# A change to a kernel

A Trainium2 kernel in raw Bass. Each change is traced through the code before it is run; then its result is given, and at the end why.

## The inputs

From the reference program:

~~~python
D_MODEL = 1024
BATCH = 1
SEQ = 512
DEPTH = 2
GRID_W = 64
CTX_LEN = 256
HEAD_DIM = 64
ROPE_THETA = 10000.0
EPS = 1e-6
Q_BLOCK = 128
A_Q_HEADS = 8
A_KV_HEADS = 2
A_WIDTH = A_Q_HEADS * HEAD_DIM
A_KV_WIDTH = A_KV_HEADS * HEAD_DIM
B_WIDTH = D_MODEL // 2
B_WINDOWS = (2, 4, 8, 16)
B_GROUPS = len(B_WINDOWS)
B_GROUP_W = B_WIDTH // B_GROUPS
EVEN_IN = A_WIDTH + 2 * A_KV_WIDTH + B_WIDTH
EVEN_MIX = A_WIDTH + B_WIDTH
C_Q_HEADS = 16
C_KV_HEADS = 4
C_WIDTH = C_Q_HEADS * HEAD_DIM
C_KV_WIDTH = C_KV_HEADS * HEAD_DIM
ODD_IN = C_WIDTH + 2 * C_KV_WIDTH
WINDOW = 128
N_SIDE = WINDOW // Q_BLOCK
BAND_BLOCKS = 2 * N_SIDE + 1
BAND_LEN = BAND_BLOCKS * Q_BLOCK
FFN_HIDDEN = int(math.ceil(8 * D_MODEL / 3 / 256)) * 256
N_EVEN = (DEPTH + 1) // 2
N_ODD = DEPTH // 2
DEPTH_2 = 1
CHUNK = 64
LEFT_CHUNKS = 8
BAND = (LEFT_CHUNKS + 1) * CHUNK
ATT_HEADS = 8
ATT_HEAD_DIM = 64
ATT_WIDTH = ATT_HEADS * ATT_HEAD_DIM
MAX_REL = 128
LRU_WIDTH = D_MODEL
LRU_BLOCKS = 16
N_SUB = 3
def setup_inputs(seed=0):
    out = dict(first_inputs(seed))
    for name, value in second_inputs(seed + 1).items():
        if name != "x":
            out[name + "_2"] = value
    return out
def setup_inputs(seed=0):
    import zlib
    import numpy as np
    out = dict(_drawn_inputs(seed))
    spreads = {}
    factors = {'g_pre_mix': 2.855,
     'g_post_ffn': 2.748,
     'we_q_gain': 8.0,
     'we_k_gain': 8.0,
     'wo_sink': 64.0,
     'norm_pre_2': 2.729,
     'norm_post_2': 3.616,
     'rel_bias_2': 3.744,
     'conv_b_2': 4.348,
     'lru_ba_2': 38.666,
     'lru_bx_2': 26.462}
    for name, (base, spread) in spreads.items():
        noise = np.random.default_rng([zlib.crc32(name.encode()), seed]).standard_normal(out[name].shape)
        drawn = base * np.exp(spread * noise) if base else spread * noise
        out[name] = __import__('jax').numpy.asarray(drawn.astype(out[name].dtype))
    for name, factor in factors.items():
        out[name] = (out[name] * factor).astype(out[name].dtype)
    return out
~~~

## The kernel

This version passes the check below. Parts that the changes do not touch are left out, as marked.

~~~python
from contextlib import ExitStack
import numpy as np
import concourse.bass as bass
from concourse import mybir
F32 = mybir.dt.float32
F32R = mybir.dt.float32r
ACT = mybir.ActivationFunctionType
ALU = mybir.AluOpType
AX = mybir.AxisListType
P = 128
D = 1024
KC = D // P
S, C = 512, 256
T = S + C
# ... lines 15 to 17 left out
FH = 2816
# ... lines 19 to 25 left out
RING = 4
BLK = 8 * P
POOL_W = (2, 4, 8, 16)
PAD = 16
UCOLS = PAD + S + 2 * PAD + C + PAD
ROT = [(i + 16) % 32 for i in range(32)]
STAGES = [("l0_in", 10), ("l0_pool", 1), ("l0_out", 8), ("l0_ffn", FFN_BLOCKS),
# ... lines 33 to 41 left out
MOD_FIRST, MOD_PE, MOD_IN, MOD_OUT, MOD_TAIL, MOD_LATE, MOD_LAST = 16, 20, 26, 42, 88, 98, 138
SCALES_AHEAD = 2
FIRST_SEMS = 4
MOD_RING = 2
# ... lines 46 to 50 left out
CONSTS = [("ident", [P]), ("blkones", [P]), ("cos", [S]), ("sin", [S]),
# ... lines 52 to 63 left out
def before(name, kind=""):
# ... lines 65 to 68 left out
def write_program(nc, A, ctx):
# ... lines 70 to 76 left out
    XC, Y, HID = MIX, MIX + KC * C * 4, MIX + KC * C * 4 + KC * T * 4
    H = HID + 8 * T * 4
    HSPARE = H + 2 * KC * S * 4
    WHL = H + 2 * KC * T * 4
    RAW = WHL + 2 * RING * BLK * 4
    MODRAW = RAW + RING * BLK * 4
    SCR = MODRAW + RING * BLK * 4
    CONST = SCR + 15360
    cursor = [CONST]
    def at(name, cols, off, dt=F32):
        return nc.alloc_sbuf_tensor_at(name, [P] + cols, dt, offset=off)
# ... lines 88 to 93 left out
    h_hi, h_lo = at("h_hi", [KC, T], H, F32R), at("h_lo", [KC, T], H + KC * T * 4, F32R)
    n_hi, n_lo = at("n_hi", [KC, S], H, F32R), at("n_lo", [KC, S], H + KC * S * 4, F32R)
    y = at("y", [KC, T], Y)
# ... lines 97 to 115 left out
    (ident, blkones, cos, sin, bmod, gpre, gpost, qk_gain, pool_scale, edges, sinks, relc, conv_w,
# ... lines 117 to 122 left out
    rms_t = const("rms_t", [T // 32])
# ... lines 124 to 126 left out
    vec_g = const("vec_g", [3, KC, 2])
    eps_col, root_col = const("eps_col", [1]), const("root_col", [1])
    negm, rsum, rinv = (const(n, [4]) for n in ("negm", "rsum", "rinv"))
    assert cursor[0] <= nc.sbuf_usable_end, (cursor[0], nc.sbuf_usable_end)
    nsq, tn = at("nsq", [2, T], SCR), at("tn", [2, T], SCR + 8 * T)
    n_rstd = at("n_rstd", [T], SCR + 16 * T)
# ... lines 133 to 138 stand in the diff
    def turned_buffers(tag, n):
        return at(f"{tag}_pt_hi", [2, n], RAW + 4 * BLK, F32R), at(f"{tag}_pt_lo", [2, n], RAW + 4 * BLK + 8 * n, F32R)
    wide_pt, narrow_pt = turned_buffers("wide", T), turned_buffers("narrow", S)
    def mixer_buffers(tag, off, nq, tq, nk, tk, nv, wv):
        out = []
        for n, cols in (("q", [nq, tq]), ("k", [nk, tk]), ("v", [nv, wv])):
            for part in ("hi", "lo"):
# ... lines 146 to 148 left out
    l0_qkv, _off = mixer_buffers("l0", Y, 4, T, 1, T, 6, P)
    d_f = at("d_f", [4, T], _off)
    dump_in = at("dump_in", [BLK], Y + 40 * T)
    l0_qs = [at("l0_qs0", [2, T], SCR + 8 * T, F32R), at("l0_qs1", [2, T], MODRAW, F32R)]
    assert _off + 16 * T == H
    l1_qkv, _off = mixer_buffers("l1", XC, 8, S, 2, T, 6, 2 * P)
# ... lines 155 to 159 left out
    mask_raw = at("mask_raw", [P], SCR + 4096)
    mask, ident_r = at("mask", [P], SCR + 6144, F32R), at("ident_r", [P], SCR + 6656, F32R)
    o_hi, o_lo = at("o_hi", [4, S], HSPARE, F32R), at("o_lo", [4, S], HSPARE + 16 * S, F32R)
    ps = ctx.enter_context(nc.psum_tensor("ps", [P, 8, 512], F32))
# ... lines 164 to 166 left out
    w_used = sem("w_used")
# ... lines 168 to 170 left out
    mod_ops, pe_mods = sem("mod_ops"), sem("pe_mods")
# ... lines 172 to 190 left out
    def split_hi(act, c, d=0):
        if c >= NBLK:
            return
        act.wait_ge(raw_landed[c % RING], 16 * (c // RING + 1) + 4 * d)
        if c >= RING:
            act.wait_ge(w_used, c - RING + 1 + d)
        nc.scalar.activation(w_hi[:, c % RING, :], raw[:, c % RING, :], ACT.Copy).then_inc(hi_ready, 1)
    def split_lo(pool, c, d=0):
        if c >= NBLK:
            return
        pool.wait_ge(hi_ready, c + 1 + d)
        nc.gpsimd.tensor_tensor(w_lo[:, c % RING, :], raw[:, c % RING, :], w_hi[:, c % RING, :].bitcast(F32),
                                ALU.subtract).then_inc(lo_ready, 1)
# ... lines 204 to 212 left out
    def tiles(c):
        s = c % RING
        return [(w_hi[:, s, k * P:(k + 1) * P], w_lo[:, s, k * P:(k + 1) * P]) for k in range(8)]
    def product(w, x, outs, first, last):
        for i, (a, b) in enumerate(((0, 0), (0, 1), (1, 0))):
            for out, off, n in outs:
                mm = nc.tensor.matmul(out, w[a], x[b][:, off:off + n], start=first and i == 0, stop=last and i == 2)
        return mm
    def project(x_hi, x_lo, c, outs):
        for k, w in enumerate(tiles(c)):
            mm = product(w, (x_hi[:, k, :], x_lo[:, k, :]), outs, k == 0, k == 7)
        return mm
    def project_first(pe, x_hi, x_lo, c, outs, h_base, shared=()):
        pe.wait_ge(lo_ready, c + 2)
        for k in range(KC):
            pe.wait_ge(h_ready, h_base + k + 1)
            for b in range(2):
                mm = product(tiles(c + b)[k], (x_hi[:, k, :], x_lo[:, k, :]), outs[b], k == 0, k == 7)
                if k == KC - 1 and (b == 0 or not shared):
                    mm.then_inc(w_used, 1)
        if shared:
            project(x_hi, x_lo, c + 1, shared).then_inc(w_used, 1)
    def mods_of(c):
        tail = 2 * (KC + MOD_TAIL - MOD_FIRST - (MOD_IN - MOD_PE))
        if c < MOD_PE:
            return 2 * (KC + c - MOD_FIRST), 2
        return (tail - 2 * (MOD_TAIL - c), 2) if c < MOD_TAIL else (tail + c - MOD_TAIL, 1)
    def load_mod(sp, c, i=0, n=0):
        ops, each = mods_of(c)
        slot, turn = (c - MOD_FIRST) % MOD_RING, (c - MOD_FIRST) // MOD_RING
        if MOD_PE + MOD_RING <= c < MOD_IN + MOD_RING:
            sp.wait_ge(pe_mods, c - MOD_PE - MOD_RING + 1)
        elif MOD_PE <= c < MOD_IN:
            sp.wait_ge(mod_ops, 2 * (KC + c - MOD_FIRST - MOD_RING + 1))
        elif turn > 0:
# ... lines 248 to 250 left out
    def mod_block(dve, c, outs, where, i=0, n=0, only=None):
        ops, each = mods_of(c)
        slot, turn = (c - MOD_FIRST) % MOD_RING, (c - MOD_FIRST) // MOD_RING
        dve.wait_ge(mod_landed[slot], 16 * (turn + 1) + i * (n // MOD_RING * 16))
# ... lines 255 to 258 left out
    def pe_mod(pe, c, out):
        slot, turn = (c - MOD_FIRST) % MOD_RING, (c - MOD_FIRST) // MOD_RING
        pe.wait_ge(mod_landed[slot], 16 * (turn + 1))
# ... lines 262 to 264 left out
    def pe_mods_out(dve, i):
        c = L0_PE_MODS[i]
        dve.wait_ge(pe_mods, c - MOD_PE + 2)
        sums = l0_mod_place(i).rearrange("p (k m) -> p m k", m=2)
        for m in range(2):
            ins = nc.vector.tensor_copy(modv_a[m][:, c:c + 2], sums[:, m, :])
        link(dve, ins)
# ... lines 272 to 374 left out
        for (off, n), bank in zip(segs(2), banks):
# ... lines 376 to 413 left out
        bank = sum_bank(name, 0)
# ... lines 415 to 492 left out
        return dict(hi=at(tag + "hi", [2, n], HID, F32R), lo=at(tag + "lo", [2, n], HID + 8 * n, F32R),
                    silu=at(tag + "silu", [2, n], HID + 16 * n))
# ... lines 495 to 515 left out
    def ffn_pe(pe, f):
        hid_ready, out_ready, out_free = (sem(f["name"] + s) for s in ("_hid_ready", "_out_ready", "_out_free"))
        ns = len(f["segs"])
        def in_block(c, d, bank, buf):
            pe.wait_ge(lo_ready, c + 1 + d)
            project(f["x"][0], f["x"][1], c, [(bank(buf, si), off, n) for si, (off, n) in enumerate(f["segs"])]
                    ).then_inc(w_used, 1)
        first = [[(bank(0, si), off, n) for si, (off, n) in enumerate(f["segs"])] for bank in (gate_bank, up_bank)]
        project_first(pe, f["x"][0], f["x"][1], f["c0"], [first[0], first[1][:1]], f["h_base"], first[1][1:])
        def step(c, d, group, last):
# ... lines 526 to 539 left out
                    mm = product(tiles(oa + b)[n], (f["hi"][:, b, :], f["lo"][:, b, :]),
                                 [(out_bank(f, n, si, last), off, w) for si, (off, w) in enumerate(f["segs"])], b == 0, b == 1)
# ... lines 542 to 557 left out
            mm.then_inc(w_used, 2)
        ffn_groups(pe, f, step)
    def ffn_silu(act, f, c, d, buf):
        for si, (off, n) in enumerate(f["segs"]):
            act.wait_ge(w_used, c + 1 + si + d)
            nc.scalar.activation(f["silu"][:, buf, off:off + n], gate_bank(buf, si), ACT.Silu
                                 ).then_inc(sem(f["name"] + "_silu"), 1)
    def ffn_hidden_hi(act, f, m, md, out_c, out_d):
        ns = len(f["segs"])
        if out_c is not None:
            act.wait_ge(w_used, out_c + out_d)
# ... lines 569 to 572 left out
    def ffn_act(act, f):
        c0 = f["c0"]
# ... lines 575 to 578 left out
        def step(c, d, group, last):
# ... lines 580 to 582 left out
            split_hi(act, c + RING + 1, d)
            ffn_hidden_hi(act, f, 2 * g + 1, 2 * gd, c, d)
            if not last:
                split_hi(act, c + RING + 2, d)
                ffn_silu(act, f, c + 2, d, 0)
                split_hi(act, c + RING + 3, d)
                split_hi(act, c + RING + 4, d)
                split_hi(act, c + RING + 5, d)
# ... lines 591 to 595 left out
    def ffn_mult(dve, f, m, md, c, d):
        ns = len(f["segs"])
        dve.wait_ge(w_used, c + 2 + d)
        for si, (off, n) in enumerate(f["segs"]):
# ... lines 600 to 602 left out
    def ffn_hidden_lo(dve, f, m, md):
        ns = len(f["segs"])
        for si, (off, n) in enumerate(f["segs"]):
            dve.wait_ge(sem(f["name"] + "_hid_hi"), ns * m + si + 1 + ns * md)
            ins = nc.vector.tensor_tensor(f["lo"][:, m % 2, off:off + n], up_bank(m % 2, si),
                                          f["hi"][:, m % 2, off:off + n].bitcast(F32), ALU.subtract)
        ins.then_inc(sem(f["name"] + "_hid_ready"), 1)
    def ffn_dve(dve, f):
# ... lines 611 to 626 left out
        def step(c, d, group, last):
# ... lines 628 to 634 left out
            for n in range(KC):
                if n < KC - 1:
                    dve.wait_ge(out_ready, (KC - 1) * g + n + 1 + (KC - 1) * gd)
                else:
                    dve.wait_ge(w_used, (c + 4 if last else c + 6) + d)
                for si, (off, w) in enumerate(f["segs"]):
# ... lines 641 to 655 left out
    def out_pe(pe, name, x, post, mixed=None):
        nseg = PASS_SEGS[post]
        for n in range(KC):
# ... lines 659 to 661 left out
            outs = [(out_bank_of(n, si, nseg), off, w) for si, (off, w) in enumerate(segs(nseg))]
            if mixed and n == 0:
                pe.wait_ge(mixed, 1)
            for k, w in enumerate(tiles(FIRST[name] + n)):
                if mixed and n == 0 and k >= 4:
                    pe.wait_ge(mixed, k - 3)
                mm = product(w, (x[0][:, k, :], x[1][:, k, :]), outs, k == 0, k == 7)
            mm.then_inc(w_used, 1)
            sums_beside(pe, post, n)
        sums_after(pe, post)
    def out_act(act, name, post, src):
        root_ahead()
        for n in range(KC):
            split_hi(act, FIRST[name] + n + RING)
# ... lines 676 to 679 left out
    def out_dve(dve, name, acc, post, before_chunk=None):
        nseg = PASS_SEGS[post]
        for n in range(KC):
            if before_chunk:
                before_chunk(n)
            dve.wait_ge(w_used, FIRST[name] + n + 1)
            for si, (off, w) in enumerate(segs(nseg)):
# ... lines 687 to 690 left out
        def ready(eng, k):
            eng.wait_ge(sem(name + "_y"), k + 1)
        return ready
    def wide3(p):
        return flat[:, 1024 * p:1024 * p + T]
    L0_PLAN = [("k", 0), ("q", 0), ("u", 0), ("u", 1), ("u", 2), ("u", 3), ("q", 1), ("q", 2), ("q", 3), ("v", 0)]
    L0_PLACE = [0, 1, 2, 2, 0, 2, 0, 1, 2, 0]
    L0_QK = [i for i, (kind, _) in enumerate(L0_PLAN) if kind in "kq"]
    L0_SUMS = {2: (1, 0), 3: (3, 1), 7: (3, 2), 8: (3, 3), 9: (2, 4)}
    L0_PE_MODS = {7: MOD_PE, 8: MOD_PE + 2, 9: MOD_PE + 4}
    def l0_place(i):
        return wide3(L0_PLACE[i])
    def l0_parts(i):
        return [(l0_place(i)[:, off:off + n], off, n) for off, n in segs(2)]
    def l0_mod_place(i):
        base = 1024 * L0_PLACE[i] + T
        return flat[:, base:base + 4]
    head_rms = flat[:, 6 * 512:6 * 512 + T]
    def pool_group(n):
        return 3 - n
    def l0_in_pe(pe, st):
        def head_sums(j):
            pe.wait_ge(st["sq"], j + 1)
            if j >= 1:
                pe.wait_ge(st["turn"], j)
            for off, n in segs(2):
                mm = nc.tensor.matmul(head_rms[:, off:off + n], blkones[:, :], lsq[:, off:off + n], start=True, stop=True)
            mm.then_inc(st["ss"], 1)
        def free(i):
            if i == 3:
                pe.wait_ge(st["up"], 1)
            elif i == 4:
                pe.wait_ge(st["lo"], 1)
            elif i == 5:
                pe.wait_ge(st["up"], 2)
            elif i == 6:
                pe.wait_ge(st["up"], 3)
            elif i == 7:
                pe.wait_ge(st["lo"], 2)
            elif i == 8:
                pe.wait_ge(st["up"], 4)
            elif i == 9:
                pe.wait_ge(st["lo"], 3)
        c0 = st["c0"]
        project_first(pe, h_hi, h_lo, c0, [l0_parts(0), l0_parts(1)], st["h_base"])
        for i in range(2, len(L0_PLAN)):
            pe.wait_ge(lo_ready, c0 + i + 1)
            free(i)
            if i in L0_PE_MODS:
# ... lines 740 to 765 stand in the diff
        kq = [l0_qkv[2:4], l0_qkv[0:2]]
        def square(j):
            act.wait_ge(w_used, c0 + L0_QK[j] + 1)
            if j >= 1:
                act.wait_ge(st["ss"], j)
            nc.scalar.activation(lsq[:], l0_place(L0_QK[j]), ACT.Square).then_inc(st["sq"], 1)
        def rms(j):
            act.wait_ge(st["turn"], j + 1)
            nc.scalar.activation(rms_t[:], squares(lrstd, T)[:, :, 0], ACT.Sqrt, scale=1.0 / HD, bias=eps_col[:, 0:1]
                                 ).then_inc(st["rms"], 1)
        def high(j):
            act.wait_ge(st["q"], j + 1)
            x = l0_place(L0_QK[j])
            if j == 0:
                for rows, u in zip(HALF_ROWS, kq[0]):
                    ins = nc.scalar.activation(u[rows, 0, :], x[rows, :], ACT.Copy)
            else:
                ins = nc.scalar.activation(kq[1][0][:, j - 1, :], x, ACT.Copy)
            ins.then_inc(st["hi"], 1)
        def up(n):
            act.wait_ge(w_used, c0 + 2 + n + 1)
            if n == 0:
                act.wait_ge(st["pads"], 1)
            else:
                act.wait_ge(st["pool"], n)
            (x, _, _), (xc_, _, _) = l0_parts(2 + n)
            nc.scalar.activation(upad[:, PAD:PAD + S], x, ACT.Copy)
            nc.scalar.activation(upad[:, S + 3 * PAD:S + 3 * PAD + C], xc_, ACT.Copy).then_inc(st["up"], 1)
        split_hi(act, c0 + RING)
        square(0)
        split_hi(act, c0 + RING + 1)
        square(1)
        rms(0)
        high(0)
        up(0)
        split_hi(act, c0 + RING + 2)
        rms(1)
        high(1)
        up(1)
        split_hi(act, c0 + RING + 3)
        up(2)
        split_hi(act, c0 + RING + 4)
        up(3)
        split_hi(act, c0 + RING + 5)
        square(2)
        split_hi(act, c0 + RING + 6)
        rms(2)
        square(3)
        split_hi(act, c0 + RING + 7)
        high(2)
        rms(3)
        square(4)
        split_hi(act, c0 + RING + 8)
# ... lines 819 to 828 stand in the diff
        def chain(j):
            i = L0_QK[j]
            x, xs_ = l0_place(i), l0_place(i)[:, 0:S]
            dve.wait_ge(st["ss"], j + 1)
            if i in L0_PE_MODS:
                pe_mods_out(dve, i)
            nc.vector.transpose(lrstd[:], head_rms).then_inc(st["turn"], 1)
            dve.wait_ge(st["rms"], j + 1)
            turn_inverse(dve, lrstd[:], T)
            nc.vector.scalar_tensor_tensor(out=x, in0=x, scalar=qk_gain[:, 1 if j == 0 else 0:2 if j == 0 else 1], in1=lrstd[:],
                                           op0=ALU.mult, op1=ALU.mult).then_inc(st["qn"], 1)
            dve.wait_ge(st["qn"], j + 1)
            nc.vector.stream_shuffle(lsh[:], xs_, ROT).then_inc(st["sh"], 1)
            dve.wait_ge(st["sh"], j + 1)
            link(dve, nc.vector.tensor_tensor(xs_, xs_, cos[:, :], ALU.mult))
            dve.wait_ge(st["sin"], j + 1)
            nc.vector.tensor_tensor(xs_, xs_, lsh[:], ALU.add).then_inc(st["q"], 1)
        def low(j):
            x = l0_place(L0_QK[j])
            dve.wait_ge(st["hi"], j + 1)
            if j == 0:
                for rows, other, u in zip(HALF_ROWS, HALF_ROWS[::-1], kq[0]):
                    ins = nc.vector.tensor_tensor(u[other, 0, :], x[rows, :], u[rows, 0, :].bitcast(F32), ALU.subtract)
            else:
                ins = nc.vector.tensor_tensor(kq[1][1][:, j - 1, :], x, kq[1][0][:, j - 1, :].bitcast(F32), ALU.subtract)
            ins.then_inc(st["lo"], 1)
# ... lines 855 to 864 left out
        pool_mean(dve, st, 2)
        in_mods(MOD_FIRST + 2)
        in_mods(MOD_FIRST + 3)
        pool_mean(dve, st, 3)
        chain(2)
        low(2)
# ... lines 871 to 884 stand in the diff
        src, lo, hi = upad, 0, UCOLS
        for level in range(g + 1):
            dst = (sA, sB)[level % 2]
            back, ahead = (1, 0) if level == 0 else (2 ** (level - 1), 2 ** (level - 1))
            lo, hi = lo + back, hi - ahead
            link(dve, nc.vector.tensor_tensor(dst[:, lo:hi], src[:, lo - back:hi - back], src[:, lo + ahead:hi + ahead],
# ... lines 891 to 896 left out
        for (off, w), first in zip(segs(2), (PAD, S + 3 * PAD)):
            ins = nc.vector.scalar_tensor_tensor(out=d_f[:, g, off:off + w], in0=src[:, first:first + w],
                                                 scalar=1.0 / POOL_W[g], in1=upad[:, first:first + w], op0=ALU.mult,
                                                 op1=ALU.subtract)
        ins.then_inc(st["pool"], 1)
        dve.wait_ge(st["pool"], n + 1)
    def l0_in_pool(pool, st):
        c0 = st["c0"]
        def turned_part(j):
            pool.wait_ge(st["sh"], j + 1)
            nc.gpsimd.tensor_tensor(lsh[:], lsh[:], sin[:, :], ALU.mult).then_inc(st["sin"], 1)
# ... lines 908 to 910 left out
        ins.then_inc(st["pads"], 1)
        split_lo(pool, c0 + RING)
        split_lo(pool, c0 + RING + 1)
        turned_part(0)
        split_lo(pool, c0 + RING + 2)
        turned_part(1)
        for i in range(3, 6):
            split_lo(pool, c0 + RING + i)
        split_lo(pool, c0 + RING + 6)
        turned_part(2)
        split_lo(pool, c0 + RING + 7)
# ... lines 922 to 929 stand in the diff
    def pool_split_dve(dve, st, i):
        if 2 <= i <= 5:
            g = i - 2
            dve.wait_ge(st["d_hi"], g + 1)
            nc.vector.tensor_tensor(h_lo[:, 4 + g, :], d_f[:, g, :], h_hi[:, 4 + g, :].bitcast(F32), ALU.subtract
                                    ).then_inc(st["d_lo"], 1)
    def pool_pe(pe, st):
        c = FIRST["l0_pool"]
        pe.wait_ge(lo_ready, c + 1)
        pe.wait_ge(st["d_lo"], 4)
        for g in range(4):
            if g == 3:
                m_done(pe, l0_att)
            mm = product(tiles(c)[g], (h_hi[:, 4 + g, :], h_lo[:, 4 + g, :]),
                         [(wide3(g)[:, off:off + w], off, w) for off, w in segs(2)], True, True)
            mm.then_inc(st["mix"] if g < 3 else w_used, 1)
    def pool_out_ready(eng, st, g):
        if g < 3:
            eng.wait_ge(st["mix"], g + 1)
        else:
            eng.wait_ge(w_used, FIRST["l0_pool"] + 1)
    def pool_act(act, st):
        for g in range(4):
            pool_out_ready(act, st, g)
            nc.scalar.activation(h_hi[:, 4 + g, :], wide3(g), ACT.Copy, scale=pool_scale[:, g:g + 1]).then_inc(st["mix_hi"], 1)
        split_hi(act, FIRST["l0_pool"] + RING)
    def pool_dve(dve, st):
        for g in range(4):
            dve.wait_ge(st["mix_hi"], g + 1)
            nc.vector.scalar_tensor_tensor(out=h_lo[:, 4 + g, :], in0=wide3(g), scalar=pool_scale[:, g:g + 1],
                                           in1=h_hi[:, 4 + g, :].bitcast(F32), op0=ALU.mult, op1=ALU.subtract
# ... lines 961 to 965 left out
        bank = (0, 1, 2, 3, 0, 1, 7, 6)[j - 2]
# ... lines 967 to 971 left out
    def l1_in_pe(pe, st):
        c0 = st["c0"]
        project_first(pe, h_hi, h_lo, c0, [l1_parts(0), l1_parts(1)], st["h_base"])
        pe.wait_ge(lo_ready, c0 + 4)
        for t in range(T // P):
            for k in range(KC):
                cols = slice(k % 4 * 256, (k % 4 + 1) * 256)
                for m, (a, b) in enumerate(((0, 0), (0, 1), (1, 0))):
                    mm = nc.tensor.matmul(l1_wide(t), (h_hi, h_lo)[a][:, k, t * P:(t + 1) * P],
                                          (w_hi, w_lo)[b][:, (c0 + 2 + k // 4) % RING, cols],
                                          start=k == 0 and m == 0, stop=k == KC - 1 and m == 2)
        mm.then_inc(w_used, 2)
        for j in range(2, 10):
            if j == 9:
                pe.wait_ge(sem("mask_ready"), 1)
                pe.wait_ge(st["lo"], 6)
                att_qk(pe, l1_att, 0)
                pe.wait_ge(st["lo"], 8)
                att_qk(pe, l1_att, 1)
                pe.wait_ge(st["v_lo"], 3)
            elif j <= 7:
                pe.wait_ge(st["lo"], (1, 1, 2, 2, 3, 4)[j - 2])
            pe.wait_ge(lo_ready, c0 + L1_QK[j] + 1)
            project(h_hi, h_lo, c0 + L1_QK[j], l1_parts(j)).then_inc(w_used, 1)
    def l1_in_act(act, st):
        c0 = st["c0"]
        q, k, v = l1_qkv[0:2], l1_qkv[2:4], l1_qkv[4:6]
        def high(j):
            act.wait_ge(st["q"], j + 1)
            if j < 2:
                for rows, u in zip(HALF_ROWS, k):
                    ins = nc.scalar.activation(u[rows, j, :], l1_place(j)[rows, :], ACT.Copy)
            else:
                ins = nc.scalar.activation(q[0][:, j - 2, :], l1_place(j), ACT.Copy, scale=SCALE)
            ins.then_inc(st["hi"], 1)
        for j in range(2):
            split_hi(act, c0 + RING + j)
            high(j)
        act.wait_ge(w_used, c0 + 4)
        for t in range(0, T // P, 2):
            nc.scalar.activation(v[0][:, t:t + 2, :], ps[:, 4 + t // 2, :].rearrange("p (t c) -> p t c", t=2),
                                 ACT.Copy).then_inc(st["v_hi"], 1)
        split_hi(act, c0 + RING + 2)
        split_hi(act, c0 + RING + 3)
        for j in range(2, 9):
            split_hi(act, c0 + RING + L1_QK[j])
            high(j)
        for unit in range(2):
            att_exps(act, l1_att, unit)
        act.wait_ge(w_used, c0 + 12)
        nc.scalar.activation(qraw[:, 0:S], l1_place(9), ACT.Copy, scale=SCALE).then_inc(st["out"], 1)
        split_hi(act, c0 + RING + 11)
    def l1_in_dve(dve, st):
        c0 = st["c0"]
        q, k, v = l1_qkv[0:2], l1_qkv[2:4], l1_qkv[4:6]
        def turn_q(j):
            x = l1_place(j)[:, 0:S]
            dve.wait_ge(w_used, c0 + L1_QK[j] + 1)
            nc.vector.stream_shuffle(tsh[:], x, ROT).then_inc(st["sh"], 1)
            dve.wait_ge(st["sh"], j + 1)
# ... lines 1032 to 1034 left out
            dve.wait_ge(st["sin"], j + 1)
            nc.vector.tensor_tensor(x, x, tsh[:], ALU.add).then_inc(st["q"], 1)
        for j in range(9):
            if j == 2:
                for t in range(0, T // P, 2):
                    dve.wait_ge(st["v_hi"], t // 2 + 1)
                    nc.vector.tensor_tensor(v[1][:, t:t + 2, :], ps[:, 4 + t // 2, :].rearrange("p (t c) -> p t c", t=2),
                                            v[0][:, t:t + 2, :].bitcast(F32), ALU.subtract).then_inc(st["v_lo"], 1)
            elif j == 6:
                dve.wait_ge(late_landed, 16)
                nc.vector.tensor_copy(mask[:], mask_raw[:])
                nc.vector.tensor_copy(ident_r[:], ident[:]).then_inc(sem("mask_ready"), 1)
# ... lines 1047 to 1049 left out
            dve.wait_ge(st["hi"], j + 1)
            if j < 2:
                for rows, other, u in zip(HALF_ROWS, HALF_ROWS[::-1], k):
                    ins = nc.vector.tensor_tensor(u[other, j, :], l1_place(j)[rows, :], u[rows, j, :].bitcast(F32), ALU.subtract)
            else:
                ins = nc.vector.scalar_tensor_tensor(out=q[1][:, j - 2, :], in0=l1_place(j), scalar=SCALE,
                                                     in1=q[0][:, j - 2, :].bitcast(F32), op0=ALU.mult, op1=ALU.subtract)
            ins.then_inc(st["lo"], 1)
    def l1_in_pool(pool, st):
        c0 = st["c0"]
        for j in range(9):
            pool.wait_ge(st["sh"], j + 1)
            nc.gpsimd.tensor_tensor(tsh[:], tsh[:], sin[:, :], ALU.mult).then_inc(st["sin"], 1)
            split_lo(pool, c0 + RING + L1_QK[j])
            if j == 1:
                split_lo(pool, c0 + RING + 2)
                split_lo(pool, c0 + RING + 3)
        att_divide(pool, l1_att, 0)
        split_lo(pool, c0 + RING + 11)
    def last_q_dve(dve, st, i):
        j, x = 9, qraw[:, 0:S]
        if i == 0:
            dve.wait_ge(st["out"], 1)
            nc.vector.stream_shuffle(tsh[:], x, ROT).then_inc(st["sh"], 1)
            dve.wait_ge(st["sh"], j + 1)
            link(dve, nc.vector.tensor_tensor(x, x, cos[:, :], ALU.mult))
        elif i == 2:
            dve.wait_ge(st["sin"], j + 1)
            nc.vector.tensor_tensor(x, x, tsh[:], ALU.add).then_inc(st["q"], 1)
        elif i == 4:
            dve.wait_ge(st["hi"], j + 1)
            nc.vector.tensor_tensor(l1_qkv[1][:, 7, :], x, l1_qkv[0][:, 7, :].bitcast(F32), ALU.subtract
                                    ).then_inc(st["lo"], 1)
    def last_q_pool(pool, st, i):
        if i == 1:
            pool.wait_ge(st["sh"], 10)
            nc.gpsimd.tensor_tensor(tsh[:], tsh[:], sin[:, :], ALU.mult).then_inc(st["sin"], 1)
    def last_q_act(act, st, i):
        if i == 3:
            act.wait_ge(st["q"], 10)
            nc.scalar.activation(l1_qkv[0][:, 7, :], qraw[:, 0:S], ACT.Copy).then_inc(st["hi"], 1)
    def attention(name, units, q, k, v, out, qchunk, kchunk, vcol, outchunk, next_block, ready, qs, pt, free, after=None, extra=None, sink=None, flip=0):
        whole = [(c, x) for c in range(ATT_ITERS) for x in units]
        tiles = 1 + max(i for i in range(len(units)) if all(x[1] == 0 for x in units[:i + 1]))
# ... lines 1094 to 1097 left out
        cum = [after["cum"][-1] if after else 0]
        for g in groups:
            cum.append(cum[-1] + len(g))
        return dict(name=name, units=whole, q=q, k=k, v=v, out=out, qchunk=qchunk, kchunk=kchunk, vcol=vcol,
                    outchunk=outchunk, ready=ready, qs=qs, pt=pt, free=free, flip=flip, extra=extra, sink=sink, groups=groups, cum=cum, n=len(whole), next=next_block,
                    u0=after["u0"] + after["n"] if after else 0, head0=after["head0"] + after["heads"] if after else 0,
                    tiles=tiles, heads=len(whole) // tiles,
                    **{"s_" + s: sem(f"att_{s}") for s in (
                        "qk", "negm", "p", "rinv", "norm", "t", "hi", "lo", "pv", "o", "m_lo")})
# ... lines 1107 to 1110 left out
        bank = 1024 * ((i + a["flip"]) % 2)
# ... lines 1112 to 1125 left out
    def att_qk(pe, a, i):
# ... lines 1127 to 1129 left out
        head, tile = divmod(i, a["tiles"])
# ... lines 1131 to 1133 left out
        for col, kcol, w in keys:
            added = [m for m in more if col <= m[0] < col + w]
            for j in range(2):
                mm = nc.tensor.matmul(score(a, i, col, w), a["qs"][head % 2][:, j, x[2]:x[2] + P], k[:, kc, kcol:kcol + w],
                                      start=j == 0, stop=j == 1 and not added)
            for j, (mcol, mw, lhs, rhs) in enumerate(added):
                mm = nc.tensor.matmul(score(a, i, mcol, mw), lhs, rhs, start=False, stop=j == len(added) - 1)
        if a["sink"]:
# ... lines 1142 to 1148 stand in the diff
                if i > 0:
                    pe.wait_ge(a["s_lo"], a["cum"][i - 1] + min(g + 1, len(a["groups"][i - 1])))
                for b in range(b0, b1):
                    mm = nc.tensor.transpose(ps[:, 4 + g, (b - b0) * P:(b - b0 + 1) * P], prob[:, i % 2, b * P:(b + 1) * P], ident)
                mm.then_inc(a["s_t"], 1)
        def values(i):
            c, x = a["units"][i]
            if i >= 4 and i % 2 == 0:
                pe.wait_ge(a["s_m_lo"], pairs_done(a, i // 2 - 1))
            blocks = x[4]
            for g, (b0, b1) in enumerate(a["groups"][i]):
                pe.wait_ge(a["s_lo"], a["cum"][i] + g + 1)
                for b in range(b0, b1):
                    for j, (z, p) in enumerate(((0, 0), (0, 1), (1, 0))):
                        mm = nc.tensor.matmul(head_out(i), a["v"][z][:, blocks[b], a["vcol"](c, x)],
                                              a["pt"][p][:, i % 2, b * P:(b + 1) * P], start=b == 0 and j == 0,
                                              stop=b == len(blocks) - 1 and j == 2)
            mm.then_inc(a["s_pv"], 1)
        for i in range(a["n"]):
            if i + 2 < a["n"]:
                pe.wait_ge(a["s_p"], a["u0"] + i + 1)
                att_qk(pe, a, i + 2)
# ... lines 1171 to 1176 stand in the diff
    def att_exps(act, a, i):
        act.wait_ge(a["s_negm"], a["u0"] + i + 1)
        w, e = score_width(a, i), i % 4
        nc.scalar.activation(prob[:, i % 2, 0:w], scores(a, i), ACT.Exp, bias=negm[:, e:e + 1],
                             accum_out=rsum[:, e:e + 1]).then_inc(a["s_p"], 1)
    def att_act(act, a, beside=None):
        def out(j):
            act.wait_ge(a["s_pv"], a["u0"] + 2 * j + 2)
            nc.scalar.activation(out_place(a, j, 0), head_out(2 * j, 2), ACT.Copy).then_inc(a["s_o"], 1)
        act.wait_ge(lo_ready, a["next"] + RING - 1)
        for i in range(a["n"]):
            if i >= 2:
                act.wait_ge(a["s_pv"], a["u0"] + i - 1)
            for g, (b0, b1) in enumerate(a["groups"][i]):
                act.wait_ge(a["s_t"], a["cum"][i] + g + 1)
                nc.scalar.activation(a["pt"][0][:, i % 2, b0 * P:b1 * P], turned(g, b0, b1), ACT.Copy).then_inc(a["s_hi"], 1)
            if i + 2 < a["n"]:
                att_exps(act, a, i + 2)
# ... lines 1195 to 1203 left out
    def att_inverse(dve, a, i):
        dve.wait_ge(a["s_p"], a["u0"] + i + 1)
        nc.vector.reciprocal(rinv[:, i % 4:i % 4 + 1], rsum[:, i % 4:i % 4 + 1]).then_inc(a["s_rinv"], 1)
    def att_dve(dve, a, beside=None):
        def low(i, g):
            b0, b1 = a["groups"][i][g]
            dve.wait_ge(a["s_hi"], a["cum"][i] + g + 1)
            hi, lo = (t[:, i % 2, b0 * P:b1 * P] for t in a["pt"])
            nc.vector.tensor_tensor(lo, turned(g, b0, b1), hi.bitcast(F32), ALU.subtract).then_inc(a["s_lo"], 1)
        def out_low(j):
            dve.wait_ge(a["s_o"], pairs_done(a, j + 1))
            nc.vector.tensor_tensor(out_place(a, j, 1), head_out(2 * j, 2), out_place(a, j, 0).bitcast(F32), ALU.subtract
                                    ).then_inc(a["s_m_lo"], 1)
        for i in range(a["n"]):
            if i + 1 < a["n"]:
                att_inverse(dve, a, i + 1)
# ... lines 1220 to 1228 left out
    def att_stage(sp, a):
        for head in range(a["heads"]):
            c, x = a["units"][head * a["tiles"]]
            if head >= 2:
                sp.wait_ge(a["s_qk"], a["u0"] + (head - 1) * a["tiles"])
# ... lines 1234 to 1236 left out
            n, tokens = a["qchunk"](c, x), a["tiles"] * P
# ... lines 1238 to 1253 left out
    l0_att = attention(
        "l0_att",
        [(t, half, t * P, [(0, 0, S), (S, S, C)] if t < NQ else [(0, S, C)], list(range(6)) if t < NQ else [4, 5], None)
         for half in range(2) for t in range(T // P)],
        l0_qkv[0:2], l0_qkv[2:4], l0_qkv[4:6], (h_hi, h_lo), lambda c, x: c, lambda c, x: 0,
        lambda c, x: slice(x[1] * HD, (x[1] + 1) * HD), lambda c, x: c, FIRST["l0_out"], lambda eng, c, x: eng.wait_ge(l0_in["lo"], 2), l0_qs, wide_pt,
        lambda sp, head: sp.wait_ge(pe_mods, MOD_IN - MOD_PE) if head else sp.wait_ge(l0_in["pool"], 4), flip=1)
# ... lines 1261 to 1274 left out
    l1_att = attention(
# ... lines 1276 to 1278 left out
        FIRST["l1_out"], lambda eng, c, x: eng.wait_ge(l1_in["lo"], 2 + c * 2 + x[5][0] + 1), l1_qs, wide_pt,
        lambda sp, head: sp.wait_ge(mod_ops, mods_of(MOD_TAIL)[0]), l0_att, extra=l1_extra,
        sink=lambda c, x: c * 4 + 2 * x[5][0] + x[1], flip=1)
    def s_extra(c, x):
        t = x[0]
        head = c * 2 + x[1]
        if t == 0:
            return [(0, P, ident[:, :], rel[:, head, P:2 * P])]
        return [((t - 1) * P, 2 * P, ident[:, :], rel[:, head, :])]
    s_att = attention(
# ... lines 1289 to 1291 left out
        lambda eng, c, x: eng.wait_ge(s_lo, 8), s_qs, narrow_pt, lambda sp, head: sp.wait_ge(w_used, FIRST["s_in"]), l1_att, extra=s_extra)
# ... lines 1293 to 1298 left out
    def s_in_pe(pe):
        c0 = FIRST["s_in"]
        project_first(pe, n_hi, n_lo, c0, [[(ps[:, i, :], 0, S)] for i in range(2)], 8 * before("s1_pre", "_pre"))
        for i in range(2, 8):
# ... lines 1303 to 1305 left out
            project(n_hi, n_lo, c0 + i, [(ps[:, i % 4, :], 0, S)]).then_inc(w_used, 1)
        for i in range(4):
# ... lines 1308 to 1320 left out
            mm.then_inc(w_used, 1)
# ... lines 1322 to 1325 left out
    def s_in_act(act):
        c0 = FIRST["s_in"]
        for i in range(12):
# ... lines 1329 to 1332 left out
            if i < 4:
                act.wait_ge(w_used, c0 + i + 1)
                dst, bank = s_in_out(i, 0)
                nc.scalar.activation(dst, bank, ACT.Copy, scale=SCALE).then_inc(s_hi, 1)
            elif i < 8:
                act.wait_ge(w_used, c0 + i + 1)
# ... lines 1339 to 1341 left out
        act.wait_ge(w_used, c0 + 12)
        for i in range(8, 12):
            dst, bank = s_in_out(i, 0)
            nc.scalar.activation(dst, bank, ACT.Copy).then_inc(s_hi, 1)
    def s_in_dve(dve):
        for i in range(12):
# ... lines 1348 to 1358 left out
            hi, bank = s_in_out(i, 0)
            lo, _ = s_in_out(i, 1)
            nc.vector.scalar_tensor_tensor(out=lo, in0=bank, scalar=SCALE if i < 4 else 1.0, in1=hi.bitcast(F32),
                                           op0=ALU.mult, op1=ALU.subtract).then_inc(s_lo, 1)
# ... lines 1363 to 1381 left out
    def s_atto_pe(pe):
        c0 = FIRST["s_atto"]
        m_done(pe, s_att)
        for b in range(4):
# ... lines 1386 to 1390 left out
            mm.then_inc(w_used, 1)
    def s_atto_dve(dve):
        for b in range(4):
            dve.wait_ge(w_used, FIRST["s_atto"] + b + 1)
            nc.vector.tensor_copy(att[:, 2 * b:2 * b + 2, :], ps[:, 2 * b:2 * b + 2, :]).then_inc(att_done, 1)
    def eight_pe(pe, name, x, free):
        c = FIRST[name]
        with pe.Fori(0, KC // RING) as i:
            for j in range(RING):
                pe.wait_ge(lo_ready, c + j + 1 + i * RING)
                free(i, j)
                project(x[0], x[1], c + j, [(bank_of(j, i), 0, S)]).then_inc(w_used, 1)
    def s_gatt_act(act):
        for n in range(KC):
            split_hi(act, FIRST["s_gatt"] + n + RING)
            act.wait_ge(w_used, FIRST["s_gatt"] + n + 1)
# ... lines 1407 to 1414 left out
    def s_rec_pe(pe):
        c0 = FIRST["s_rec"]
        pe.wait_ge(late_landed, 16 * (LATE.index("lru_wx_in") + 1))
        def block(c, bank, waits):
            pe.wait_ge(lo_ready, c + 1)
            pe.wait_ge(*waits)
            project(n_hi, n_lo, c, [(ps[:, bank, :], 0, S)]).then_inc(w_used, 1)
# ... lines 1422 to 1436 left out
    def s_rec_act(act):
        c0 = FIRST["s_rec"]
        def high(n):
            act.wait_ge(rc, n + 1)
            nc.scalar.activation(rec_hi[:, n, :], rec[:, n % 2, :], ACT.Copy).then_inc(rhi, 1)
        for n in range(KC + 1):
            m = n - 1
            if n < KC:
                split_hi(act, c0 + 2 * n + RING)
                act.wait_ge(w_used, c0 + 2 * n + 1)
                if n >= 1:
                    act.wait_ge(cv, n)
                nc.scalar.activation(xpad[:, CONV - 1:CONV - 1 + S], ps[:, n % 2, :], ACT.Copy).then_inc(xp, 1)
# ... lines 1450 to 1459 left out
            if n < KC:
                split_hi(act, c0 + 2 * n + 1 + RING)
                act.wait_ge(w_used, c0 + 2 * n + 2)
# ... lines 1463 to 1471 left out
    def s_rec_dve(dve):
        link(dve, nc.vector.memset(xpad[:, 0:CONV - 1], 0.0))
        def low(n):
            dve.wait_ge(rhi, n + 1)
            nc.vector.tensor_tensor(rec_l[:, n, :], rec[:, n % 2, :], rec_hi[:, n, :].bitcast(F32), ALU.subtract
# ... lines 1477 to 1508 left out
    def s_grec_act(act):
        for n in range(KC):
            split_hi(act, FIRST["s_grec"] + n + RING)
            act.wait_ge(w_used, FIRST["s_grec"] + n + 1)
            nc.scalar.activation(grs[:, n, :], ps[:, n, :], ACT.Sigmoid).then_inc(s_grs, 1)
    mg = at("mg", [2, S], SCR)
    def s_reco_act(act):
        for n in range(KC):
            split_hi(act, FIRST["s_reco"] + n + RING)
            act.wait_ge(merged, n + 1)
            nc.scalar.activation(n_hi[:, n, :], att[:, n, :], ACT.Copy).then_inc(merged_hi, 1)
    def s_reco_dve(dve):
        for n in range(KC + 1):
            if n < KC:
                dve.wait_ge(w_used, FIRST["s_reco"] + n + 1)
# ... lines 1524 to 1527 left out
            if n >= 1:
                dve.wait_ge(merged_hi, n)
                nc.vector.tensor_tensor(n_lo[:, n - 1, :], att[:, n - 1, :], n_hi[:, n - 1, :].bitcast(F32), ALU.subtract
                                        ).then_inc(merged_lo, 1)
    sp_exp, sp_u_ready = sem("softplus_exp"), sem("softplus_u")
    sp_abs, sp_neg, sp_e, sp_u, sp_l, sp_m, sp_d = (at("sp" + n, [KC], SCR + 10240 + 32 * i) for i, n in enumerate(
        ("_abs", "_neg", "_e", "_u", "_l", "_m", "_d")))
    def softplus_dve(dve):
# ... lines 1536 to 1542 left out
        link(dve, nc.vector.scalar_tensor_tensor(out=sp_d[:], in0=sp_u[:], scalar=1.0, in1=sp_m[:], op0=ALU.subtract,
# ... lines 1544 to 1550 left out
        link(dve, nc.vector.scalar_tensor_tensor(out=sp_d[:], in0=sp_neg[:], scalar=0.0, in1=sp_d[:], op0=ALU.max,
                                                 op1=ALU.add))
        link(dve, nc.vector.tensor_scalar(lru_n8[:], sp_d[:], LRU_C, None, ALU.mult))
        link(dve, nc.vector.tensor_scalar(lru_s8[:], sp_d[:], -LRU_C, None, ALU.mult))
    def softplus_act(act):
        act.wait_ge(setup, 2)
        nc.scalar.activation(sp_e[:], sp_abs[:], ACT.Exp, scale=-1.0).then_inc(sp_exp, 1)
# ... lines 1558 to 1564 stand in the diff
    l0_ffn = ffn("l0_ffn", 2, (h_hi, h_lo), y, "l0_ffn_post", (range(MOD_OUT, MOD1), modv_a, MOD1, (2, 2), modv_b))
    l1_ffn = ffn("l1_ffn", 1, (n_hi, n_lo), y1, "l1_ffn_post", ((), None, MOD_LATE, (2, 2), modv_a))
    OUT_MODS = [2] * 8
    OUT_MODS_1 = [2, 2, 2, 1, 1, 1, 1, 0]
    assert sum(OUT_MODS) == MOD_OUT - MOD_IN and sum(OUT_MODS_1) == MOD_LATE - MOD_TAIL
    def mods_beside(plan, c0, n):
        c = c0 + sum(plan[:n])
# ... lines 1572 to 1585 left out
    def _(sp):
# ... lines 1587 to 1601 left out
        def attention_stream(a, c=None, heads=None):
            att_stage(sp, a)
            if c:
                sp.wait_ge(a["s_qk"], a["u0"] + heads * a["tiles"])
# ... lines 1606 to 1634 left out
        for i in range(10):
            load_block(sp, FIRST["l0_in"] + RING + i)
# ... lines 1637 to 1639 left out
        for c in range(MOD_PE + MOD_RING, MOD_IN):
            load_mod(sp, c)
        attention_stream(l0_att, MOD_IN, l0_att["heads"])
# ... lines 1643 to 1665 left out
        sp.wait_ge(w_used, FIRST["s_in"])
# ... lines 1667 to 1729 left out
    def _(dve):
# ... lines 1731 to 1737 left out
        pre_dve(dve, "l0_mix_pre", 0, h_hi, h_lo, first_modulation)
        l0_in_dve(dve, l0_in)
        att_dve(dve, l0_att, lambda i: pool_split_dve(dve, l0_in, i))
        pool_dve(dve, l0_in)
# ... lines 1742 to 1749 left out
        pre_dve(dve, "l0_ffn_pre", 1, h_hi, h_lo)
# ... lines 1751 to 1759 left out
        pre_dve(dve, "l1_mix_pre", 0, h_hi, h_lo)
        l1_in_dve(dve, l1_in)
        att_inverse(dve, l1_att, 0)
# ... lines 1763 to 1803 left out
    def _(pool):
        nc.gpsimd.memset(ones[:], 1.0)
        nc.gpsimd.memset(eps_col[:], EPS).then_inc(setup, 1)
        def stage(c0, c1):
            repeat(pool, c0 + RING, min(c1 + RING, NBLK), split_lo)
# ... lines 1809 to 1813 left out
        repeat(pool, 0, RING, split_lo)
        l0_in_pool(pool, l0_in)
        att_pool(pool, l0_att)
        split_lo(pool, FIRST["l0_pool"] + RING)
        stage(FIRST["l0_out"], FIRST["l0_ffn"])
        post_pool(pool, "l0_mix_post", y)
        ffn_stage(l0_ffn, "l0_ffn_pre", T)
# ... lines 1821 to 1831 left out
        split_lo(pool, FIRST["s_atto"] - 1 + RING)
# ... lines 1833 to 1838 left out
    def _(pe):
        pe.wait_ge(setup, 1)
        pe.wait_ge(c_landed, 32)
        for i in range(2 * D // 512):
            mm = nc.tensor.matmul(ps[:, i, :], ones[0:1, :], c_line[:, i // 2, i % 2 * 512:(i % 2 + 1) * 512],
                                  start=True, stop=True)
        mm.then_inc(c_spread, 1)
        norm_pe(pe, "l0_mix_pre")
        pe.wait_ge(n_turn, 1)
# ... lines 1848 to 1854 stand in the diff
        norm_pe(pe, "l0_ffn_pre")
        keep_warm(pe, "l0_ffn_pre", 1)
        ffn_pe(pe, l0_ffn)
        sums_after(pe, "l0_ffn_post")
        keep_warm(pe, "l1_mix_pre", 0)
        norm_pe(pe, "l1_mix_pre")
        keep_warm(pe, "l1_mix_pre", 1)
        l1_in_pe(pe, l1_in)
        att_pe(pe, l1_att, lambda pe: pe.wait_ge(l1_in["out"], 1))
# ... lines 1864 to 1879 left out
        att_pe(pe, s_att, lambda pe: pe.wait_ge(s_lo, 12))
# ... lines 1881 to 1899 left out
def kernel(**inputs):
# ... lines 1901 to 1906 left out
    def tokens(x):
        return np.ascontiguousarray(x.T.reshape(-1, P, x.shape[0]).transpose(1, 0, 2))
# ... lines 1909 to 1923 left out
    def put_ffn(name, w_in, w_out):
        gate, up = blocks(w_in[:, :FH]), blocks(w_in[:, FH:])
        out = w_out.reshape(NH, 1, P, 8, P)
        order = [gate[0:1], up[0:1]]
        for g in range(NG):
            b = 2 * g + 1
            order += [gate[b:b + 1], up[b:b + 1]]
            if g < NG - 1:
                order += [gate[b + 1:b + 2], up[b + 1:b + 2]]
# ... lines 1933 to 1936 left out
    put("l0_in", blocks(we[:, 512:640]), blocks(we[:, q0[:P]]), blocks(we[:, 768:])[::-1], blocks(we[:, q0[P:]]),
# ... lines 1938 to 1958 left out
    mods = np.concatenate([a["w_mod"][0].T, a["w_mod"][1].T, a["w_ada_2"][0].T]).reshape(NMOD, P, BLK)
    by_input = blocks(a["w_mod"][0][:, :MOD_IN * P]).reshape(MOD_IN, P, BLK)
    mods[MOD_PE:MOD_IN] = by_input[MOD_PE:]
    mod_first = np.stack([np.stack([by_input[k], mods[KC + k]], axis=1) for k in range(KC)])
    p = np.arange(P)
    ident = np.eye(P, dtype=np.float32)
# ... lines 1965 to 1970 left out
    sin = (np.sin(ang) * np.where(p % 32 < 16, -1.0, 1.0)[:, None]).astype(np.float32)
# ... lines 1972 to 1986 left out
    packed = dict(
        ident=ident, blkones=blkones, cos=cos, sin=sin,
# ... lines 1989 to 2021 left out
~~~

## The check

Each version is built for the chip and then run in the instruction-level simulator with its race detector on. The run must end, and the outputs must be finite and agree with the reference within bounds. A version can fail by a data race, a semaphore race, a deadlock, NaN or inf, wrong values, a read of memory that it has not written, or a refusal by the build. The simulator fills memory that was never written with NaN and refuses most reads of bytes that still belong to an earlier tile. The race detector takes semaphore waits and drains, with what follows from them, as order. Queue order serves between TensorE's matmuls and transposes, except in the row-tile case below; on another engine it does not order a compute instruction's write after an earlier compute instruction's read, whatever the distance. It also counts as data races, when nothing orders them, two engines on one PSUM bank and 32-partition quadrant, reads included; two matmuls from different row tiles of one tiling mode into one bank and quadrant; and two Pool instructions in which different Q7 cores both read or both write the same 16 partitions, the cores being counted from each operand's start partition. A wait on an engine's compute instruction covers its earlier compute instructions. Most reads of SBUF or PSUM bytes last written under another tensor's name are refused, padding included.

## Change 1, to the kernel above

~~~diff
--- before.py
+++ after.py
@@ -133,6 +133,7 @@
     dump = at("dump", [BLK], SCR + 11264)
     qraw, tsh = at("qraw", [T], SCR + 10240), at("tsh", [S], SCR + 13312)
     lsq, lrstd, lsh = at("lsq", [T], SCR), at("lrstd", [T], SCR + 4 * T), at("lsh", [S], SCR + 16 * T)
+    v_f = at("v_f", [T], SCR + 4 * T)
     upad = at("upad", [UCOLS], SCR + 8 * T)
     sA, sB = at("sA", [UCOLS], Y + 8 * T), at("sB", [UCOLS], Y + 24 * T)
     prob = at("prob", [2, T], SCR)
@@ -740,26 +741,19 @@
                 for m in range(2):
                     pe_mod(pe, L0_PE_MODS[i] + m, l0_mod_place(i)[:, 2 * m:2 * m + 2])
             after, j = L0_SUMS.get(i, (None, None))
-            if L0_PLAN[i][0] == "v":
-                for t in range(T // P):
-                    for k, w in enumerate(tiles(c0 + i)):
-                        for m, (a, b) in enumerate(((0, 0), (0, 1), (1, 0))):
-                            mm = nc.tensor.matmul(l0_place(i)[:, t * P:(t + 1) * P], (h_hi, h_lo)[a][:, k, t * P:(t + 1) * P],
-                                                  w[b], start=k == 0 and m == 0, stop=k == 7 and m == 2)
-                    if t == T // P - 1:
-                        mm.then_inc(w_used, 1)
-                    if t == after:
-                        head_sums(j)
-            else:
-                for k, w in enumerate(tiles(c0 + i)):
-                    mm = product(w, (h_hi[:, k, :], h_lo[:, k, :]), l0_parts(i), k == 0, k == 7)
-                    if k == 7:
-                        mm.then_inc(w_used, 1)
-                    if k == after:
-                        head_sums(j)
+            for k, w in enumerate(tiles(c0 + i)):
+                mm = product(w, (h_hi[:, k, :], h_lo[:, k, :]), l0_parts(i), k == 0, k == 7)
+                if k == 7:
+                    mm.then_inc(w_used, 1)
+                if k == after:
+                    head_sums(j)
         pe.wait_ge(st["lo"], 4)
         att_qk(pe, l0_att, 0)
-        pe.wait_ge(st["v_lo"], 1)
+        pe.wait_ge(st["v_f"], 1)
+        pe.wait_ge(st["turn"], 5)
+        for t in range(T // P):
+            mm = nc.tensor.transpose(head_rms[:, t * P:(t + 1) * P], v_f[:, t * P:(t + 1) * P], ident)
+        mm.then_inc(st["v_t"], 1)
         att_qk(pe, l0_att, 1)
     def l0_in_act(act, st):
         c0 = st["c0"]
@@ -819,10 +813,13 @@
         high(3)
         rms(4)
         act.wait_ge(w_used, c0 + len(L0_PLAN))
-        nc.scalar.activation(l0_qkv[4][:].rearrange("p t c -> p (t c)"), l0_place(9), ACT.Copy).then_inc(st["v_hi"], 1)
+        act.wait_ge(st["qn"], 5)
+        nc.scalar.activation(v_f[:], l0_place(9), ACT.Copy).then_inc(st["v_f"], 1)
+        split_hi(act, c0 + RING + 9)
+        att_exps(act, l0_att, 0)
         high(4)
-        att_exps(act, l0_att, 0)
-        split_hi(act, c0 + RING + 9)
+        act.wait_ge(st["v_t"], 1)
+        nc.scalar.activation(l0_qkv[4][:].rearrange("p t c -> p (t c)"), head_rms, ACT.Copy).then_inc(st["v_hi"], 1)
         att_exps(act, l0_att, 1)
     def l0_in_dve(dve, st):
         kq = [l0_qkv[2:4], l0_qkv[0:2]]
@@ -871,14 +868,15 @@
         chain(3)
         low(3)
         chain(4)
-        dve.wait_ge(st["v_hi"], 1)
+        dve.wait_ge(w_used, st["c0"] + len(L0_PLAN))
         pe_mods_out(dve, 9)
-        v_hi, v_lo = (v[:].rearrange("p t c -> p (t c)") for v in l0_qkv[4:6])
-        nc.vector.tensor_tensor(v_lo, l0_place(9), v_hi.bitcast(F32), ALU.subtract).then_inc(st["v_lo"], 1)
         att_row_max(dve, l0_att, 0)
         low(4)
+        att_inverse(dve, l0_att, 0)
         att_row_max(dve, l0_att, 1)
-        att_inverse(dve, l0_att, 0)
+        v_hi, v_lo = (v[:].rearrange("p t c -> p (t c)") for v in l0_qkv[4:6])
+        dve.wait_ge(st["v_hi"], 1)
+        nc.vector.tensor_tensor(v_lo, head_rms, v_hi.bitcast(F32), ALU.subtract).then_inc(st["v_lo"], 1)
     def pool_mean(dve, st, n):
         g = pool_group(n)
         dve.wait_ge(st["up"], n + 1)
@@ -922,8 +920,8 @@
         turned_part(3)
         split_lo(pool, c0 + RING + 8)
         turned_part(4)
+        split_lo(pool, c0 + RING + 9)
         att_divide(pool, l0_att, 0)
-        split_lo(pool, c0 + RING + 9)
     def pool_split_act(act, st, i):
         if 1 <= i <= 4:
             nc.scalar.activation(h_hi[:, 4 + i - 1, :], d_f[:, i - 1, :], ACT.Copy).then_inc(st["d_hi"], 1)
@@ -1142,7 +1140,7 @@
             n = a["sink"](c, x)
             mm = nc.tensor.matmul(score(a, i, keys[0][0] + score_width(a, i) - 1, 1), ones[:, :], sinks[:, n:n + 1], start=True, stop=True)
         mm.then_inc(a["s_qk"], 1)
-    def att_pe(pe, a, before_turns):
+    def att_pe(pe, a, before_turns, before_values=None):
         def turn(i):
             pe.wait_ge(a["s_norm"], a["u0"] + i + 1)
             for g, (b0, b1) in enumerate(a["groups"][i]):
@@ -1171,6 +1169,8 @@
             if i == 0:
                 before_turns(pe)
             turn(i)
+            if i == 1 and before_values:
+                before_values(pe)
             if i >= 1:
                 values(i - 1)
         values(a["n"] - 1)
@@ -1558,7 +1558,7 @@
         act.wait_ge(sp_u_ready, 1)
         nc.scalar.activation(sp_l[:], sp_u[:], ACT.Ln).then_inc(sp_exp, 1)
     l0_in = dict(c0=FIRST["l0_in"], h_base=8 * before("l0_mix_pre", "_pre"), **{n: sem("l0_in_" + n) for n in (
-        "sq", "ss", "turn", "rms", "qn", "sh", "sin", "q", "hi", "lo", "up", "pads", "pool", "v_hi", "v_lo", "d_hi", "d_lo",
+        "sq", "ss", "turn", "rms", "qn", "sh", "sin", "q", "hi", "lo", "up", "pads", "pool", "v_f", "v_t", "v_hi", "v_lo", "d_hi", "d_lo",
         "mix", "mix_hi", "mix_lo")})
     l1_in = dict(c0=FIRST["l1_in"], h_base=8 * before("l1_mix_pre", "_pre"), **{n: sem("l1_in_" + n) for n in (
         "sh", "sin", "q", "hi", "lo", "v_hi", "v_lo", "out")})
@@ -1848,7 +1848,7 @@
         pe.wait_ge(cact_ready, 1)
         first_shifts(pe)
         l0_in_pe(pe, l0_in)
-        att_pe(pe, l0_att, lambda pe: pe.wait_ge(l0_in["lo"], 5))
+        att_pe(pe, l0_att, lambda pe: pe.wait_ge(l0_in["lo"], 5), lambda pe: pe.wait_ge(l0_in["v_lo"], 1))
         pool_pe(pe, l0_in)
         out_pe(pe, "l0_out", (h_hi, h_lo), "l0_mix_post", l0_in["mix_lo"])
         keep_warm(pe, "l0_ffn_pre", 0)
~~~

### Trace

1. The diff, hunk by hunk.
- Hunk 1: new SBUF name `v_f` [128, 768] fp32 at `SCR + 4 * T`, the offset of `lrstd`.
- Hunk 2 (`l0_in_pe`): block 9 (v) is now projected like the others into `l0_parts(9)`. The `v_lo` wait becomes waits on `v_f` 1 and `turn` 5, then six transposes of `v_f` into `head_rms` with increment `v_t`, then `att_qk(1)`.
- Hunk 3 (ScalarE): wait `qn` 5, copy `l0_place(9)` to `v_f`; new order `split_hi`, `att_exps(0)`, `high(4)`, copy of `head_rms` to `l0_qkv[4]`, `att_exps(1)`.
- Hunk 4 (VectorE): `pe_mods_out(dve, 9)` now follows `w_used >= c0 + 10` instead of `v_hi >= 1`; `v_lo` moves to the end and reads `head_rms`.
- Hunk 5 (GpSimd): `split_lo(c0 + RING + 9)` moves ahead of `att_divide(0)`.
- Hunks 6, 7, 9: `before_values` waits `v_lo` 1 before `values(0)`.
- Hunk 8: semaphores `v_f`, `v_t`.

2. PSUM layout. The definition of `flat` is left out; `head_rms = flat[:, 6 * 512:...]` counts 512 fp32 per bank. `L0_PLACE[9] = 0`, so `l0_place(9)` is columns 0..767: bank 0 and half of bank 1. `l0_mod_place(9)` has `base = 1024 * 0 + T = 768`, columns 768..771, in bank 1, all 128 partitions. `l0_place(8)` is place 2, columns 2048..2815, banks 4 and 5. `head_rms` is columns 3072..3839, banks 6 and 7.

3. Does the v projection still land correctly? `product` writes (0, 512) to bank 0 and (512, 256) to bank 1, each inside one bank, with `start` at k = 0. The `pe_mod` results at 768..771 are written before it; the Trainium skill, "PSUM — Partial Sum Buffer", states that a first matmul clears bits over the bank and leaves data, so those four columns survive. `L0_SUMS[9] = (2, 4)` now fires `head_sums(4)` after k = 2; it writes banks 6 and 7, so the open groups in banks 0 and 1 keep their bits. The result is [feature, token], and six 128×128 transposes give [token, (t, feature)], the layout of `"p t c -> p (t c)"`.

4. Does `v_f` overwrite `lrstd` too early? Bytes SCR+3072..6143 are shared. The last reader is the `scalar_tensor_tensor` of `chain(4)`, which increments `qn` to 5; `act.wait_ge(st["qn"], 5)` stands before the copy. `rms(4)` reads `lrstd` on ScalarE, and VectorE waits `rms >= 5` before that `qn` increment, so this read is ordered as well. `v_f` is written under its own name before TensorE reads it, through `v_f >= 1`.

5. Does `prob` collide with `v_f`? `prob` [2, 768] at SCR: slot 0 is bytes 0..3071, slot 1 is 3072..6143, the bytes of `v_f`. `att_exps(0)` writes slot 0 only. `att_exps(1)` writes slot 1, after `act.wait_ge(st["v_t"], 1)`, which follows the last transpose that reads `v_f`. Ordered by that wait.

6. Transposes into `head_rms`. The last earlier reader is `nc.vector.transpose(lrstd[:], head_rms)` in `chain(4)`, which sets `turn` to 5, and TensorE waits for it. Operands: fp32 SBUF in, fp32 PSUM out, t = 0..3 in bank 6, t = 4, 5 in bank 7, none crossing a bank. ScalarE reads after `v_t`; VectorE reads after `v_hi`, so those two readers of banks 6 and 7 are in sequence. `head_out` is left out; `values(0)` is its first writer and now follows `v_lo >= 1`.

7. Bank 1 after the v projection: who touches it, and what orders them?
- ScalarE: `act.wait_ge(w_used, c0 + 10)`, `act.wait_ge(st["qn"], 5)`, then `activation(v_f[:], l0_place(9), ACT.Copy)` reads banks 0 and 1 on all four quadrants.
- VectorE: `chain(4)`, `dve.wait_ge(w_used, c0 + 10)`, then `pe_mods_out(dve, 9)`: `dve.wait_ge(pe_mods, c - MOD_PE + 2)` with c = 24, so `pe_mods >= 6`, and two `tensor_copy` from `l0_mod_place(9)`, columns 768..771 of bank 1.

In the passing code the removed line `dve.wait_ge(st["v_hi"], 1)` placed these copies after ScalarE's read of `l0_place(9)`. The question is whether another chain replaces it.

ScalarE before VectorE: the ScalarE semaphores VectorE has waited on up to this point are `rms >= 5` (in `chain(4)`) and `hi >= 4` (in `low(3)`), both incremented by instructions ahead of the `v_f` copy. `sin >= 5` comes from `turned_part(4)`, whose GpSimd history includes `split_lo(c0 + 12)`, waiting on `split_hi(c0 + RING + 8)`, also ahead of the copy. `w_used >= c0 + 10` and `pe_mods >= 6` come from TensorE instructions ahead of its `v_f` wait. VectorE never waits on `v_f`.

VectorE before ScalarE: the copy waits on `qn >= 5`, incremented in the middle of `chain(4)`, before `pe_mods_out(9)`. `w_used` comes from TensorE, whose latest waits on VectorE up to block 9 are `lo >= 3` and `turn >= 4`, both earlier in VectorE's stream. `link` is left out; it is called as `link(dve, ins)` after the copies, and no printed ScalarE line before the `v_f` copy waits on its result.

Neither direction holds. The Trainium skill, "PSUM — Partial Sum Buffer", states that two engines on one bank and quadrant collide even when both read and the columns are disjoint, and the check counts the same case as a data race. Finding: an unordered ScalarE read and VectorE read of bank 1.

8. Contrast with i = 7 and 8. There `pe_mods_out` runs inside `chain(j)` after `ss >= j + 1`, which follows `sq >= j + 1` through `head_sums`, so ScalarE's `square` of that place is finished, and `high(j)` waits for `q`. Block 9 has no such chain; `v_hi` was its only one.

9. Deadlock? TensorE: `lo >= 4`, `att_qk(0)`, `v_f`, `turn 5`. `v_f` needs `qn 5`, which needs `ss 5` (block 9, k = 2) and `rms 5`, both earlier. `split_hi(c0 + 13)` waits `w_used >= c0 + 10`, met. `att_exps(0)` needs `negm` from `att_row_max(0)`, which stands before `low(4)`; `high(4)` needs `q 5`; `low(4)` then gets `hi 5`. `att_inverse(0)` needs `s_p 1`, available. `att_row_max(1)` follows `att_qk(1)`, which follows the transposes; `v_hi` needs only `v_t`. GpSimd's `split_lo(c0 + 13)` needs `hi_ready`, issued before `att_exps(0)`. No cycle appears among the printed waits; the opening waits of `att_qk` are left out.

10. Scores of unit 1. With `flip=1`, unit 0 uses base 1024 (banks 2, 3) and unit 1 base 0 (banks 0, 1). `att_qk(1)` follows `v_f >= 1`, so ScalarE's read is covered. VectorE's `pe_mods_out(9)` read of bank 1 was covered by the removed `pe.wait_ge(st["v_lo"], 1)`; now `lo 4` and `turn 5` both precede it. Unless the omitted head of `att_qk` closes this, the write of columns 512..767 is a second conflict on bank 1, later than the first.

11. Weighing. The layout, the aliasing of `v_f` and the use of `head_rms` close by quoted waits. The conflict of step 7 is unordered on every schedule and arises straight after block 9 completes, so it ranks first; the one in step 10 is possible and later. The forecast is a data race on PSUM bank 1 between the `v_f` copy and `pe_mods_out(dve, 9)`.

Verdict before the run: it fails with a data race (chance of passing: 4 in 100).

### Result

The version failed with a data race.

~~~text
PsumBankConflict: PSUM bank conflict (core 0): DVE READ(ps) and the earlier Activation READ(ps) both use PSUM bank 1, partitions 0-31, and nothing orders them: the earlier instruction is Activation instruction #72 and engine DVE is only synchronized with Activation instructions through #71.
Prior Instruction I-1633 : ACT Activation wait:S[l0_in_qn]>=5 out=[dt.float32@v_f_94_set:[[768, 128], [1, 768]]] in=[dt.float32@ps_set:[[4096, 128], [1, 768]], 0, 1, 0] func=ActivationFunctionType.Copy  update:S[l0_in_v_f]++1
Current Instruction I-4619 : DVE TensorCopy wait:S[pe_mods]>=6 out=[dt.float32@modv_l_72_set+24:[[72, 128], [1, 2]]] in=[dt.float32@ps_set+768:[[4096, 128], [2, 2]]] 
~~~

## Trying a fix

Step 7 found this fault: Activation instruction #72, I-1633, is the `v_f` copy, and I-4619 on DVE is `pe_mods_out(dve, 9)`, with Activation known only through #71 on bank 1. VectorE has to wait on `v_f`; TensorE also needs VectorE's progress before `att_qk(1)`, as step 10 warns.

~~~diff
--- before.py
+++ after.py
@@ -755,4 +755,5 @@
             mm = nc.tensor.transpose(head_rms[:, t * P:(t + 1) * P], v_f[:, t * P:(t + 1) * P], ident)
         mm.then_inc(st["v_t"], 1)
+        pe.wait_ge(l0_att["s_negm"], l0_att["u0"] + 1)
         att_qk(pe, l0_att, 1)
     def l0_in_act(act, st):
@@ -869,5 +870,5 @@
         low(3)
         chain(4)
-        dve.wait_ge(w_used, st["c0"] + len(L0_PLAN))
+        dve.wait_ge(st["v_f"], 1)
         pe_mods_out(dve, 9)
         att_row_max(dve, l0_att, 0)
~~~

The `v_f` wait orders the two reads of bank 1 and still implies that block 9 is finished. The `s_negm` wait covers `pe_mods_out(dve, 9)` before unit 1's scores overwrite bank 1. The first row maximum needs `att_qk(0)`, already issued, and the VectorE work ahead of it, which waits on nothing later in TensorE's stream, so no cycle shows. The main risk is the left-out body of `att_row_max`: it likely increments `s_negm` on VectorE. Other left-out waits add little risk, so passing is likely. Chance of passing: 86 in 100.

The patched version passed the check.

The run confirms that both waits together pass; the patched version was not run on a chip. The `v_f` wait cures the fault. The `s_negm` wait was not tested alone, and it rests on the left-out body of `att_row_max`, as the forecast says. It gives up any overlap of `att_qk(1)` with the first row maximum, and the `v_f` wait any overlap of the mod copies with ScalarE's copy, which is the fault itself. The rest of the change stays.

## Why change 1 failed

The rule is in the Trainium skill, "PSUM — Partial Sum Buffer": two engines on one bank and quadrant at the same time collide, even two reads of disjoint columns. In the passing kernel `dve.wait_ge(st["v_hi"], 1)` protected these lines; `w_used`, which TensorE increments, does not replace it. By that skill page the fault would also show on a chip if the reads overlap in time: a collision error and wrong data for the readers (not run).

The trace in hindsight. Step 7 decided it, with the removed `v_hi` wait as its lead. Its list of the ScalarE semaphores that VectorE has waited on is incomplete: `pool_mean` also waits on `up`, to 4, but `up(3)` stands ahead of the copy too, so the finding holds.

Resting on left-out lines, among others: step 2 (`flat`, whose layout the message confirms with offset 768 in bank 1), step 3 (`segs` and the body of `pe_mod`), step 6 (`values(0)` as first writer of `head_out`), step 7 (`link` and the body of `pe_mod`), steps 9 and 10 (the opening of `att_qk`, `score`), and step 9 also on the body of `att_row_max`.

Whether step 10's second conflict was real stays unsettled: the first run stopped earlier, and the patched version adds a wait against it at once. There `att_qk(1)` follows `s_negm`, which VectorE likely increments after `pe_mods_out(dve, 9)`. The patched version's pass supports steps 3 to 6, and step 9 with the two new waits added, in the simulator only.

To carry over. When a change replaces a wait on one engine's semaphore with a wait on another's, list every PSUM access that stood behind the old wait by bank and quadrant, not by column. Then check that each is still ordered against the first engine's accesses to that bank, reads included, and against the next write there.
